# Start-up rework: layer 0's first norm on TensorE, a deeper shift-weight ring, mask tile moved, start-up work reordered on all engines

A Trainium2 kernel in raw Bass, reviewed for correctness before it was run.

## The reference

~~~python
import math
import jax, jax.numpy as jnp
from jax import lax
import numpy as np
D_MODEL = 1024
BATCH = 1
SEQ = 1024
DEPTH = 2
SSM_WIDTH = D_MODEL // 2
SSM_GROUP = 16
SSM_GROUPS = SSM_WIDTH // SSM_GROUP
SSM_STATE = 64
DT_MIN = 1e-3
DT_MAX = 1e-1
N_HEADS = 8
QK_NOPE = 64
QK_ROPE = 32
QK_DIM = QK_NOPE + QK_ROPE
V_DIM = 64
Q_LORA = 256
KV_LORA = 128
ROPE_BASE = 10000.0
Q_BLOCK = 128
D_FF = -(-8 * D_MODEL // (3 * 256)) * 256
N_MOD = 6
EPS = 1e-6
IN_SIZES = (SSM_WIDTH, Q_LORA, KV_LORA, QK_ROPE, D_MODEL, D_MODEL)
IN_COLS = SSM_WIDTH + Q_LORA + KV_LORA + QK_ROPE + 2 * D_MODEL
kernel_name = "hybrid_s5_mla_adaln_trunk"
def rms_norm(x, g):
    xf = x.astype(jnp.float32)
    y = xf * lax.rsqrt(jnp.mean(xf * xf, axis=-1, keepdims=True) + EPS)
    return (y * g.astype(jnp.float32)).astype(x.dtype)
def rope(x, cos, sin):
    x1, x2 = jnp.split(x, 2, axis=-1)
    return jnp.concatenate([x1 * cos - x2 * sin, x2 * cos + x1 * sin], axis=-1)
def _ssm_combine(left, right):
    a1r, a1i, b1r, b1i = left
    a2r, a2i, b2r, b2i = right
    return (a2r * a1r - a2i * a1i,
            a2r * a1i + a2i * a1r,
            a2r * b1r - a2i * b1i + b2r,
            a2r * b1i + a2i * b1r + b2i)
def s5_mixer(u, a_re, a_im, log_dt, b_re, b_im, c_re, c_im, d_skip, w_glu, b_glu):
    f32 = jnp.float32
    bsz, L, _ = u.shape
    dt = jnp.exp(log_dt.astype(f32))[:, None]
    ar = a_re.astype(f32)
    ai = a_im.astype(f32)
    mag = jnp.exp(ar * dt)
    abar_re = mag * jnp.cos(ai * dt)
    abar_im = mag * jnp.sin(ai * dt)
    den = ar * ar + ai * ai
    nr = abar_re - 1.0
    ni = abar_im
    coef_re = ((nr * ar + ni * ai) / den)[..., None]
    coef_im = ((ni * ar - nr * ai) / den)[..., None]
    br = b_re.astype(f32)
    bi = b_im.astype(f32)
    bbar_re = coef_re * br - coef_im * bi
    bbar_im = coef_re * bi + coef_im * br
    ug = u.reshape(bsz, L, SSM_GROUPS, SSM_GROUP).astype(f32)
    bu_re = jnp.einsum('blgm,gpm->blgp', ug, bbar_re)
    bu_im = jnp.einsum('blgm,gpm->blgp', ug, bbar_im)
    a_seq_re = jnp.broadcast_to(abar_re[None, None], (1, L, SSM_GROUPS, SSM_STATE))
    a_seq_im = jnp.broadcast_to(abar_im[None, None], (1, L, SSM_GROUPS, SSM_STATE))
    _, _, h_re, h_im = lax.associative_scan(
        _ssm_combine, (a_seq_re, a_seq_im, bu_re, bu_im), axis=1)
    y = (jnp.einsum('blgp,gmp->blgm', h_re, c_re.astype(f32))
         - jnp.einsum('blgp,gmp->blgm', h_im, c_im.astype(f32))
         + d_skip.astype(f32).reshape(SSM_GROUPS, SSM_GROUP) * ug)
    y = jax.nn.gelu(y.reshape(bsz, L, SSM_WIDTH)).astype(u.dtype)
    return y * jax.nn.sigmoid(y @ w_glu + b_glu)
def mla_mixer(cq_in, ckv_in, kr_in, positions, cos, sin, q_norm_g, w_uq, kv_norm_g, w_uk, w_uv):
    bsz, L, _ = cq_in.shape
    cq = rms_norm(cq_in, q_norm_g)
    q = (cq @ w_uq).reshape(bsz, L, N_HEADS, QK_DIM)
    q = jnp.concatenate([q[..., :QK_NOPE],
                         rope(q[..., QK_NOPE:], cos[:, :, None], sin[:, :, None])], axis=-1)
    ckv = rms_norm(ckv_in, kv_norm_g)
    k_nope = (ckv @ w_uk).reshape(bsz, L, N_HEADS, QK_NOPE)
    v = (ckv @ w_uv).reshape(bsz, L, N_HEADS, V_DIM)
    k_pe = rope(kr_in[:, :, None, :], cos[:, :, None], sin[:, :, None])
    k = jnp.concatenate([k_nope, jnp.broadcast_to(k_pe, (bsz, L, N_HEADS, QK_ROPE))], axis=-1)
    scale = QK_DIM ** -0.5
    nb = L // Q_BLOCK
    qb = q.reshape(bsz, nb, Q_BLOCK, N_HEADS, QK_DIM).transpose(1, 0, 2, 3, 4)
    pb = positions.reshape(bsz, nb, Q_BLOCK).transpose(1, 0, 2)
    neg = jnp.finfo(jnp.float32).min
    def attend_block(args):
        qi, pi = args
        s = jnp.einsum('bqhd,bkhd->bhqk', qi, k).astype(jnp.float32) * scale
        mask = positions[:, None, None, :] <= pi[:, None, :, None]
        p = jax.nn.softmax(jnp.where(mask, s, neg), axis=-1).astype(v.dtype)
        return jnp.einsum('bhqk,bkhd->bqhd', p, v)
    o = lax.map(attend_block, (qb, pb))
    return o.transpose(1, 0, 2, 3, 4).reshape(bsz, L, N_HEADS * V_DIM)
def setup_inputs(seed: int = 0) -> dict:
    key = jax.random.key(seed)
    ks = jax.random.split(key, 32)
    nrm = jax.random.normal
    Lr = DEPTH
    G, P, M = SSM_GROUPS, SSM_STATE, SSM_GROUP
    x = nrm(ks[0], (BATCH, SEQ, D_MODEL), jnp.float32)
    c = nrm(ks[1], (BATCH, D_MODEL), jnp.float32)
    offset = jax.random.randint(ks[2], (BATCH, 1), 0, 4096, dtype=jnp.int32)
    positions = offset + jnp.arange(SEQ, dtype=jnp.int32)[None, :]
    n_idx = jnp.arange(P, dtype=jnp.float32)
    inv2 = 0.5 ** 0.5
    return {
        "x": x,
        "c": c,
        "positions": positions,
        "w_ada": nrm(ks[3], (Lr, D_MODEL, N_MOD * D_MODEL)) * (0.5 * D_MODEL ** -0.5),
        "b_ada": nrm(ks[4], (Lr, N_MOD * D_MODEL)) * 0.01,
        "norm1_g": 1.0 + 0.01 * nrm(ks[5], (Lr, D_MODEL)),
        "w_in": nrm(ks[6], (Lr, D_MODEL, IN_COLS)) * D_MODEL ** -0.5,
        "ssm_a_re": -0.5 * jnp.exp(0.02 * nrm(ks[7], (Lr, G, P))),
        "ssm_a_im": math.pi * n_idx[None, None, :] + 0.01 * nrm(ks[8], (Lr, G, P)),
        "ssm_log_dt": jax.random.uniform(ks[9], (Lr, G), jnp.float32, math.log(DT_MIN), math.log(DT_MAX)),
        "ssm_b_re": nrm(ks[10], (Lr, G, P, M)) * (inv2 * M ** -0.5),
        "ssm_b_im": nrm(ks[11], (Lr, G, P, M)) * (inv2 * M ** -0.5),
        "ssm_c_re": nrm(ks[12], (Lr, G, M, P)) * (inv2 * P ** -0.5),
        "ssm_c_im": nrm(ks[13], (Lr, G, M, P)) * (inv2 * P ** -0.5),
        "ssm_d": nrm(ks[14], (Lr, SSM_WIDTH)),
        "w_glu": nrm(ks[15], (Lr, SSM_WIDTH, SSM_WIDTH)) * SSM_WIDTH ** -0.5,
        "b_glu": nrm(ks[16], (Lr, SSM_WIDTH)) * 0.01,
        "w_a_out": nrm(ks[17], (Lr, SSM_WIDTH, D_MODEL)) * SSM_WIDTH ** -0.5,
        "q_norm_g": 1.0 + 0.01 * nrm(ks[18], (Lr, Q_LORA)),
        "w_uq": nrm(ks[19], (Lr, Q_LORA, N_HEADS * QK_DIM)) * Q_LORA ** -0.5,
        "kv_norm_g": 1.0 + 0.01 * nrm(ks[20], (Lr, KV_LORA)),
        "w_uk": nrm(ks[21], (Lr, KV_LORA, N_HEADS * QK_NOPE)) * KV_LORA ** -0.5,
        "w_uv": nrm(ks[22], (Lr, KV_LORA, N_HEADS * V_DIM)) * KV_LORA ** -0.5,
        "w_b_out": nrm(ks[23], (Lr, N_HEADS * V_DIM, D_MODEL)) * (N_HEADS * V_DIM) ** -0.5,
        "w_out": nrm(ks[24], (Lr, D_MODEL, D_MODEL)) * D_MODEL ** -0.5,
        "norm2_g": 1.0 + 0.01 * nrm(ks[25], (Lr, D_MODEL)),
        "w_gate": nrm(ks[26], (Lr, D_MODEL, D_FF)) * D_MODEL ** -0.5,
        "w_up": nrm(ks[27], (Lr, D_MODEL, D_FF)) * D_MODEL ** -0.5,
        "w_down": nrm(ks[28], (Lr, D_FF, D_MODEL)) * D_FF ** -0.5,
        "final_g": 1.0 + 0.01 * nrm(ks[29], (D_MODEL,)),
    }
def reference(x, c, positions, w_ada, b_ada, norm1_g, w_in, ssm_a_re, ssm_a_im, ssm_log_dt,
              ssm_b_re, ssm_b_im, ssm_c_re, ssm_c_im, ssm_d, w_glu, b_glu, w_a_out,
              q_norm_g, w_uq, kv_norm_g, w_uk, w_uv, w_b_out, w_out, norm2_g,
              w_gate, w_up, w_down, final_g):
    inv_freq = ROPE_BASE ** (-jnp.arange(0, QK_ROPE, 2, dtype=jnp.float32) / QK_ROPE)
    ang = positions.astype(jnp.float32)[..., None] * inv_freq
    cos = jnp.cos(ang).astype(x.dtype)
    sin = jnp.sin(ang).astype(x.dtype)
    split_pts = [int(s) for s in np.cumsum(IN_SIZES)[:-1]]
    c_act = jax.nn.silu(c)
    for l in range(DEPTH):
        mod = (c_act @ w_ada[l] + b_ada[l])[:, None, :]
        sh1, sc1, g1, sh2, sc2, g2 = jnp.split(mod, N_MOD, axis=-1)
        h = rms_norm(x, norm1_g[l]) * (1.0 + sc1) + sh1
        z = h @ w_in[l]
        u, cq_in, ckv_in, kr_in, gate_a, gate_b = jnp.split(z, split_pts, axis=-1)
        y_a = s5_mixer(u, ssm_a_re[l], ssm_a_im[l], ssm_log_dt[l], ssm_b_re[l], ssm_b_im[l],
                       ssm_c_re[l], ssm_c_im[l], ssm_d[l], w_glu[l], b_glu[l]) @ w_a_out[l]
        y_b = mla_mixer(cq_in, ckv_in, kr_in, positions, cos, sin, q_norm_g[l], w_uq[l],
                        kv_norm_g[l], w_uk[l], w_uv[l]) @ w_b_out[l]
        merged = jax.nn.sigmoid(gate_a) * y_a + jax.nn.sigmoid(gate_b) * y_b
        x = x + g1 * (merged @ w_out[l])
        h = rms_norm(x, norm2_g[l]) * (1.0 + sc2) + sh2
        x = x + g2 * ((jax.nn.silu(h @ w_gate[l]) * (h @ w_up[l])) @ w_down[l])
    return rms_norm(x, final_g)
_drawn_inputs = setup_inputs
def setup_inputs(seed=0):
    import zlib
    import numpy as np
    out = dict(_drawn_inputs(seed))
    spreads = {}
    factors = {'b_ada': 4.471,
     'norm1_g': 8.0,
     'ssm_a_re': 64.0,
     'ssm_a_im': 64.0,
     'ssm_log_dt': 64.0,
     'ssm_b_re': 64.0,
     'ssm_b_im': 64.0,
     'ssm_c_re': 64.0,
     'ssm_c_im': 64.0,
     'b_glu': 34.476,
     'q_norm_g': 8.0,
     'kv_norm_g': 8.0,
     'norm2_g': 8.0,
     'final_g': 33.738}
    for name, (base, spread) in spreads.items():
        noise = np.random.default_rng([zlib.crc32(name.encode()), seed]).standard_normal(out[name].shape)
        drawn = base * np.exp(spread * noise) if base else spread * noise
        out[name] = __import__('jax').numpy.asarray(drawn.astype(out[name].dtype))
    for name, factor in factors.items():
        out[name] = (out[name] * factor).astype(out[name].dtype)
    return out
~~~

## The kernel before

This version passed the check below.

Parts that the change does not touch are left out, as marked.

~~~python
from contextlib import ExitStack
import math
import numpy as np
import concourse.bass as bass
from concourse import mybir
from concourse.alu_op_type import AluOpType as ALU
ACT = mybir.ActivationFunctionType
F32 = mybir.dt.float32
F32R = mybir.dt.float32r
BF16 = mybir.dt.bfloat16
I32 = mybir.dt.int32
P = 128
EPS = 1e-6
QK_NOPE, QK_ROPE, V_DIM = 64, 32, 64
QK_DIM = QK_NOPE + QK_ROPE
MASK_UNIT = 2.0 ** 93
TWO_PI_PARTS = (6.28125, 0.0019350051879882812, 3.0199159819567e-07)
ROUND = 12582912.0
MAX_ANGLE = 3.1415925
ROPE_ROWS = 6
CONSTS = 5
SSM_GROUP, SSM_STATE = 16, 64
DVE_CONSTS = 6
# ... lines 24 to 51 left out
def state_space_rows(a_re, a_im, log_dt, b_re, b_im, c_re, c_im, d):
# ... lines 53 to 58 left out
    d_rows = np.tile(d.reshape(depth, groups, SSM_GROUP).transpose(0, 2, 1), (1, P // SSM_GROUP, 1))
# ... lines 60 to 63 left out
def trunk(nc, x, c, positions, pos_q, row_consts, state_space, rope_const, w_first, w_ada, w_in, w_glu, w_a_out, w_uq, w_uk, w_uv,
          w_b_out, w_out, w_gate, w_up, w_down, out):
    DEPTH, _, D = w_ada.shape
    SEQ = x.shape[1]
    KT = D // P
    TT = SEQ // P
    HALF = SEQ // 2
    SSM = w_glu.shape[1]
    G, N_STATE, M = SSM // SSM_GROUP, SSM_STATE, SSM_GROUP
    CH = 8
    NC = SEQ // CH
    Q_LORA, KV_LORA = w_uq.shape[1], w_uk.shape[1]
    HEADS = w_uk.shape[2] // QK_NOPE
    PAIRS = HEADS // 2
    FT = w_gate.shape[2] // P
    CHUNKS = FT // 2
    SPLIT = (0, SSM, SSM + Q_LORA, SSM + Q_LORA + KV_LORA, SSM + Q_LORA + KV_LORA + QK_ROPE)
    assert (D, SEQ, SSM, G, N_STATE, M, Q_LORA, KV_LORA, HEADS) == (1024, 1024, 512, 32, 64, 16, 256, 128, 8)
    assert CH * M == P and FT % 2 == 0 and CHUNKS % 2 == 1
    U_PRE = 0
    U_U = 2
    U_GATE = 6
    U_CKV, U_CQ, U_KR = 22, 23, 25
    LATENTS = ((2,), (0, 1))
    LATENT_ORDER = (2, 0, 1)
    U_HEAD = 26
    U_GLU = 34
    U_MERGE = 36
    U_OUT = 44
    U_FFN = 52
    UNITS = U_FFN + 3 * FT
    assert UNITS % 2 == 0
    xs_dram = nc.dram_tensor("xs_scratch", (P, KT, SEQ), F32, kind="Internal").ap()
    gate_dram = nc.dram_tensor("gate_scratch", (2 * KT, P, SEQ), F32, kind="Internal").ap()
    u_dram = nc.dram_tensor("u_scratch", (P, G, CH, M), F32, kind="Internal").ap()
    y_dram = nc.dram_tensor("y_scratch", (4, P, SEQ), F32, kind="Internal").ap()
    mask_dram = nc.dram_tensor("mask_scratch", (P, TT, SEQ), BF16, kind="Internal").ap()
    rope_dram = nc.dram_tensor("rope_scratch", (2, P, SEQ), F32, kind="Internal").ap()
    c_dram = nc.dram_tensor("c_scratch", (1, D), F32, kind="Internal").ap()
    inv_dram = nc.dram_tensor("inv_scratch", (HEADS, SEQ), F32, kind="Internal").ap()
    ctx = ExitStack()
    with ctx:
# ... lines 106 to 141 left out
        K = 1024
        def place(kib):
            where[0] = zero + kib * K
        place(0)
# ... lines 146 to 184 left out
        assert where[0] <= zero + 96 * K
        place(96)
        o_hi = sb("o_hi", [P, PAIRS, SEQ], F32R)
        o_lo = sb("o_lo", [P, PAIRS, SEQ], F32R)
        bb, bb_sw = b_st, b_sw
        place(12)
        powers = sb("powers", [P, 2, 3, G, 16])
        c_n = sb("c_n", [P, G, M])
# ... lines 193 to 195 left out
        assert where[0] <= zero + 32 * K
        place(96)
        ut = sb("ut", [P, 2, 4, NC])
        yc = sb("yc", [P, CH, 8 * M])
# ... lines 200 to 205 left out
        assert where[0] <= zero + 128 * K
        place(136)
        pw_down = sb("pw_down", [P, 4, G, CH])
        z_tmp = sb("z_tmp", [P, 3, 4, NC])
        g_sb = z_tmp[:, 0, :, :]
        toe_col = sb("toe_col", [P, 4, M])
        shift = sb("shift", [P, P + (CH - 1) * M])
        assert where[0] <= zero + 148 * K
        where[0] = tables_at
# ... lines 215 to 220 left out
        assert where[0] <= tables_at + 24 * K
        place(8)
        yt = sb("yt", [P, 4, SEQ])
        y_lo_a = sb("y_lo_a", [P, 2, SEQ], F32R)
        place(32)
        y_hi = sb("y_hi", [P, 4, SEQ], F32R)
        glu_s = sb("glu_s", [P, 2, SEQ])
        place(140)
        y_lo_b = sb("y_lo_b", [P, 2, SEQ], F32R)
        place(0)
        yg_hi = sb("yg_hi", [P, 4, SEQ], F32R)
        place(128)
        yg_lo = sb("yg_lo", [P, 4, SEQ], F32R)
        m_sum = sb("m_sum", [P, SEQ])
        place(16)
        gl = sb("gl", [P, 2, SEQ])
        m_ab = sb("m_ab", [P, 2, SEQ])
        mg_hi = sb("mg_hi", [P, KT, SEQ], F32R)
        mg_lo = sb("mg_lo", [P, KT, SEQ], F32R)
        place(0)
        hid_hi = sb("hid_hi", [P, 2, 2, SEQ], F32R)
        hid_lo = sb("hid_lo", [P, 2, 2, SEQ], F32R)
        place(128)
        silu = sb("silu", [P, 2, SEQ])
        next_raw = sb("next_raw", [P, 2, 1024])
        next_c = sb("next_c", [P, 1024])
        assert where[0] <= zero + 148 * K
        place(32)
        first_raw = sb("first_raw", [P, 2, D])
        shift_raw = sb("shift_raw", [P, 2, D])
        hi_bias = sb("hi_bias", [P, TT])
        lo_bias = sb("lo_bias", [P, TT])
        pos_i = sb("pos_i", [P, SEQ], I32)
        pos_f = sb("pos_f", [P, SEQ])
        posq_i = sb("posq_i", [P, TT], I32)
        posq_i2 = sb("posq_i2", [P, TT], I32)
        ang = sb("ang", [P, SEQ])
        ang_k = sb("ang_k", [P, SEQ])
        half = sb("half", [P, SEQ])
        sin_t = sb("sin_t", [P, SEQ])
        pos_i2 = sb("pos_i2", [P, SEQ], I32)
        pos_lo = sb("pos_lo", [P, SEQ])
        mask_t = sb("mask_t", [P, 2, SEQ])
        first_c = sb("first_c", [P, D])
        assert where[0] <= zero + 96 * K
        place(32)
        fin = sb("fin", [P, KT, SEQ])
        ps = ctx.enter_context(nc.psum_tensor("ps", [P, 8, 512], F32))
        def pair(b, lo=0, hi=P):
            return ps[lo:hi, b:b + 2, :].rearrange("p a b -> p (a b)")
        credits = []
        def count(name, per_layer, before=0, credit=0):
            counter = Count(ctx.enter_context(nc.semaphore(name)), per_layer, before + credit)
            if credit:
                credits.append((counter, credit))
            return counter
        SLOT = 32 * (UNITS // 2)
# ... lines 278 to 281 left out
        waited = count("waited", 0)
        const_loaded = count("const_loaded", 0)
        x_in_loaded = count("x_in_loaded", 0)
        pool_const = count("pool_const", 0)
        dve_const = count("dve_const", 0)
        act_const = count("act_const", 0)
        angles_ready = count("angles_ready", 0)
        first_loaded = [count("first0_loaded", 0), count("first1_loaded", 0)]
        first_mm = count("first_mm", 0)
        shift_loaded = [count("shift0_loaded", 0), count("shift1_loaded", 0)]
        shift_used = count("shift_used", 0)
        c_stored = count("c_stored", 0)
        c_loaded = count("c_loaded", 32)
        mask_step = count("mask_step", 0)
        mask_sum = count("mask_sum", 0)
        x_spilled = count("x_spilled", 16)
        sq_ready = [count("sq0_ready", 2 * KT), count("sq1_ready", 2 * KT)]
        sq_added = [count("sq0_added", 2 * (KT - 1)), count("sq1_added", 2 * (KT - 1))]
        sq_mm = count("sq_mm", 4)
        std_ready = count("std_ready", 4)
        rstd_ready = count("rstd_ready", 4)
        rb_mm = count("rb_mm", 4)
        rb_ready = count("rb_ready", 4)
# ... lines 305 to 311 left out
        z_act = count("z_act", 8 + 2 * KT)
        tables_ready = count("tables_ready", 0)
        tables_stored = count("tables_stored", 48)
        tables_loaded = count("tables_loaded", 48)
# ... lines 316 to 400 left out
        def apart(eng):
            eng.sem_inc(waited.sem, 1)
        abar_powers = powers[:, :, 0, :, :]
        def raw_slot(n):
# ... lines 405 to 416 left out
        PLAIN = [(lambda t: t, lambda t: t)]
        HEAD = head_pieces(None)
# ... lines 419 to 426 left out
        KR = kr_pieces()
# ... lines 428 to 457 left out
        STEPS = 2 * TT * PAIRS
        U_STEPS = (1, 2, 3, 4, 5, 6, 0, 7)
        QE, KE, QO, VS, KO = range(5)
# ... lines 461 to 475 left out
        def half_cols(t):
            return slice(t * HALF, (t + 1) * HALF)
        def tile_products(pe, s, bank, hi, lo, kts, n_cols=P, col=0, first=True, last=True):
            kts = list(kts)
            view_h = whi[:, s, :].rearrange("p (k n) -> p k n", n=n_cols)
# ... lines 481 to 491 left out
        def _(sp):
            for dst, src in ((cols[:, :, :], row_consts), (rope_sb[:, :], rope_const), (posq_i[:, :], pos_q)):
                sp.dma_start(dst, src).then_inc(const_loaded.sem, 16)
            sp.dma_start(first_c[:, :], c.broadcast_to([P, D])).then_inc(const_loaded.sem, 16)
            sp.dma_start(pos_i[:, :], positions[0].rearrange("(o n) -> o n", o=1).broadcast_to([P, SEQ]))\
                .then_inc(const_loaded.sem, 16)
            def load_ada(l, m, k, number, dst=ada_raw):
                s = k % 2
                if number is not None:
                    sp.wait_ge(ada_used.sem, number)
                    apart(sp)
                sp.dma_start(dst[:, s, :], w_ada[l][m * D + k * P:m * D + (k + 1) * P, :]).then_inc(ada_loaded[s].sem, 16)
            def s5_parameters(l):
                sp.dma_start(s5p[:, :], state_space[l]).then_inc(s5_loaded.sem, 16)
            for k in range(KT):
                sp.dma_start(x_sb[:, k, :], x[k * P:(k + 1) * P, :]).then_inc(x_in_loaded.sem, 16)
            for k in range(KT):
                s = k % 2
                if k >= 2:
                    sp.wait_ge(first_mm.sem, k - 1)
                sp.dma_start(first_raw[:, s, :], w_first[k * P:(k + 1) * P, :]).then_inc(first_loaded[s].sem, 16)
                if k >= 2:
                    sp.wait_ge(shift_used.sem, k - 1)
                sp.dma_start(shift_raw[:, s, :], w_ada[0][k * P:(k + 1) * P, :]).then_inc(shift_loaded[s].sem, 16)
            s5_parameters(0)
            for l in range(DEPTH):
                w_in_l = w_in[l]
                def u_unit(n):
                    src = w_in_l[2 * n * P:(2 * n + 2) * P, 0:SSM]
                    return [(raw[:, n % 2, k * SSM:(k + 1) * SSM], src[k * P:(k + 1) * P, :]) for k in range(2)]
                def tile_unit(n, w, col, kts=KT):
                    src = w[:, col].rearrange("(k p) n -> p k n", p=P)
                    dst = raw[:, n % 2, 0:kts * P].rearrange("p (k n) -> p k n", k=kts)
                    h = kts // 2
                    return [(dst[:, 0:h, :], src[:, 0:h, :]), (dst[:, h:kts, :], src[:, h:kts, :])]
                def gate_unit(u, t):
                    col = SPLIT[4] + t * P
                    load_unit(sp, l, u, tile_unit(u, w_in_l, slice(col, col + P)))
                for t in range(2):
                    gate_unit(U_PRE + t, t)
                for n in range(4):
                    load_unit(sp, l, U_U + n, u_unit(n))
                sp.wait_ge(tables_ready.sem, 1)
                sp.dma_start(mask_dram, mask[:, :, :]).then_inc(tables_stored.sem, 16)
                for side, table in enumerate((tq, tk)):
                    sp.dma_start(rope_dram[side], table[:, :]).then_inc(tables_stored.sem, 16)
                sp.wait_ge(c_stored.sem, 16)
                wait(sp, sq_mm, l, 2)
                apart(sp)
                sp.dma_start(c_bc[:, :], c_dram.broadcast_to([P, D])).then_inc(c_loaded.sem, 16)
# ... lines 542 to 589 left out
                def row_scales(i, head):
# ... lines 591 to 593 left out
                    sp.dma_start(inv_dram[n].rearrange("(t p) -> p t", p=P), row_inv[:, head, :],
                                 allow_slow_non_contiguous=True).then_inc(inv_stored.sem, 16)
                    wait(sp, inv_stored, l, 16 * (n + 1))
                    apart(sp)
# ... lines 598 to 663 left out
                if l + 1 < DEPTH:
                    s5_parameters(l + 1)
                def chunk_units(cc, q, tile, after_first=None):
                    n = U_FFN + 4 + 6 * cc
# ... lines 668 to 698 left out
        def _(pool):
            pool.memset(ident[:, :], 0.0).then_inc(pool_const.sem, 1)
            pool.wait_ge(pool_const.sem, 1)
            pool.affine_select(out=ident[:, :], in_=ident[:, :], compare_op=ALU.not_equal, fill=1.0, base=0,
                               pattern=[[-1, P]], channel_multiplier=1).then_inc(pool_const.sem, 1)
            def add_squares(l, occ, t, k):
                wait(pool, sq_ready[t], l, KT * occ + k + 1)
                if k == 1:
                    wait(pool, sq_mm, l, 2 * occ + t - 1)
                else:
                    wait(pool, sq_added[t], l, (KT - 1) * occ + k - 1)
                total = sq_sum[:, half_cols(t)]
                pool.tensor_tensor(total, sq_ring[:, 2 * t, :] if k == 1 else total, sq_ring[:, 2 * t + k % 2, :],
                                   ALU.add).then_inc(sq_added[t].sem, 1)
            for k in range(1, KT):
                for t in range(2):
                    add_squares(0, 0, t, k)
            for t in range(2):
                split_lo(pool, 0, U_PRE + t)
            for l in range(DEPTH):
                def matrices(b):
                    j, step = b % 2, [9 * b]
                    grp = slice(4 * b, 4 * b + 4)
                    def by_powers(v, powers):
                        return v[:, grp, powers].unsqueeze(3).broadcast_to([P, 4, CH, M])
                    def by_channels(v):
# ... lines 725 to 825 left out
                for n in range(KT - 2):
                    split_lo(pool, l, U_OUT + n + 2)
                    if n:
                        for t in range(2):
                            add_squares(l, 1, t, n)
                add_squares(l, 1, 0, KT - 2)
                add_squares(l, 1, 0, KT - 1)
                split_lo(pool, l, U_FFN)
                add_squares(l, 1, 1, KT - 2)
                split_lo(pool, l, U_FFN + 1)
                add_squares(l, 1, 1, KT - 1)
                apart(pool)
                with pool.Fori(0, CHUNKS - 1) as i:
# ... lines 839 to 842 left out
                for k in range(1, KT):
                    add_squares(l + 1, 0, 0, k)
                for k in range(1, KT):
                    if k == 4 and l + 1 < DEPTH:
                        split_lo(pool, l + 1, U_PRE)
                    add_squares(l + 1, 0, 1, k)
                if l + 1 < DEPTH:
                    split_lo(pool, l + 1, U_PRE + 1)
        @block.tensor
        def _(pe):
            pe.wait_ge(pool_const.sem, 2)
            pe.wait_ge(act_const.sem, 1)
            for k in range(KT):
                pe.wait_ge(first_loaded[k % 2].sem, 16 * (k // 2 + 1))
                for n in range(KT):
                    last = pe.matmul(ps[:, 0, n:n + 1], first_raw[:, k % 2, n * P:(n + 1) * P], c_act[:, k:k + 1],
                                     start=(k == 0 and n == 0), stop=(k == KT - 1), skip_group_check=True)
                last.then_inc(first_mm.sem, 1)
            def mean_squares(l, o):
                occ, half = divmod(o, 2)
                wait(pe, sq_added[half], l, (KT - 1) * (occ + 1))
                for t in range(4 * half, 4 * half + 4):
                    last = pe.matmul(ps[:, 6, t:t + 1], sq_sum[:, t * P:(t + 1) * P], mean_col[:, :],
                                     start=True, stop=True)
                last.then_inc(sq_mm.sem, 1)
            def norm_scale(l, o):
                half = o % 2
                wait(pe, rstd_ready, l, o + 1)
                for t in range(4):
                    last = pe.matmul(ps[:, 4 + half, t * P:(t + 1) * P],
                                     rstd[:, 0, 4 * half + t:4 * half + t + 1].broadcast_to([P, P]), ident[:, 0:P],
                                     start=True, stop=True)
                last.then_inc(rb_mm.sem, 1)
            mean_squares(0, 0)
            norm_scale(0, 0)
            for l in range(DEPTH):
                def early_gate(t, k):
                    if k == 0:
                        unit_ready(pe, l, U_PRE + t)
                        if t:
                            wait(pe, dn_ev, l, -3)
                    wait(pe, h_ready, l, k + 1)
                    last = tile_half(pe, t, (7, 0)[t], 0, h_hi, h_lo, k, k == 0, k == KT - 1)
                    if k == KT - 1:
                        last.then_inc(unit_used.sem, 1)
                for k in range(3):
                    early_gate(0, k)
                early_gate(1, 0)
                early_gate(1, 1)
                early_gate(0, 3)
                mean_squares(l, 1)
                early_gate(1, 2)
                early_gate(0, 4)
                early_gate(0, 5)
                early_gate(1, 3)
                early_gate(0, 6)
                early_gate(0, 7)
                norm_scale(l, 1)
                for k in range(4, KT):
                    early_gate(1, k)
# ... lines 903 to 936 left out
                def batch_states(b):
                    j = b % 2
                    wait(pe, s5_tr_ev, l, 3 * b + 3)
                    for side, mt in enumerate((mt_1, mt_2)):
                        for g in range(4):
                            last = pe.matmul(ps[:, 4 + side, g * P:(g + 1) * P], mt[:, j, g, :], ut[:, j, g, :],
                                             start=True, stop=True)
                    last.then_inc(v12_mm.sem, 1)
                    for g in range(4):
                        last = pe.matmul(ps[:, 6, g * M:(g + 1) * M], be[:, j, g, :, :].rearrange("p j m -> p (j m)"),
                                         c_n[:, 4 * b + g, :], start=True, stop=True)
                    last.then_inc(toe_col_mm.sem, 1)
                def batch_shifts(b):
                    wait(pe, toe_col_done, l, b + 1)
                    for jj in range(CH):
                        lo = (CH - 1 - jj) * M
                        last = pe.matmul(ps[:, 6, jj * 4 * M:(jj + 1) * 4 * M], shift[:, lo:lo + P],
                                         toe_col[:, :, :].rearrange("p g m -> p (g m)"), start=True, stop=True)
                    last.then_inc(toe_mm.sem, 1)
                def batch_outputs(b):
# ... lines 957 to 976 left out
                def s5_part(h):
# ... lines 978 to 980 left out
                    if part == 2 and b >= 2 and b % 2 == 0 and b < 8:
                        channel_rows(b // 2 - 1)
                def half_unit(u, b, half):
                    end = tile_products(pe, u % 2, b, h_hi, h_lo, [(k, k) for k in range(4 * half, 4 * half + 4)],
                                        first=(half == 0), last=(half == 1))
# ... lines 986 to 1045 left out
                def keys(i, t, bank):
                    s = (U_HEAD + 2 * i) % 2
                    products(pe, [ps[:, bank, :]], whi[:, s, 256:384], wlo[:, s, 256:384],
                             [halves(latn_hi, latn_lo, 2)[t]], True, True)[0].then_inc(side_mm.sem, 1)
                def values(i, t, bank):
                    s = (U_HEAD + 2 * i + 1) % 2
# ... lines 1052 to 1213 left out
                first_up(0, 0, (3,))
                mean_squares(l, 3)
                first_up(1, 0, (2,))
                first_up(0, 0, (4,))
# ... lines 1218 to 1236 left out
                wait(pe, hid_ready, l, 2 * last_chunk + 2)
                for half in range(2):
                    for t in range(KT):
                        n, d = 8 * half + t, t // 4
                        if half == 0 and t % 4 == 0:
                            unit_ready(pe, l, UNITS - 2 + d)
                        wait(pe, dn_ev, l, 8 * last_chunk + (n - 3 if n >= 4 else n // 2 - 1))
                        for k in range(2):
                            col = k * 4 * P + (t % 4) * P
                            end = products(pe, [ps[:, n % 4, :]], whi[:, d, col:col + P], wlo[:, d, col:col + P],
                                           [halves(hid_hi[:, 0], hid_lo[:, 0], k)[half]], k == 0, k == 1)
                        end[0].then_inc((unit_used if half and t % 4 == 3 else dn_mm).sem, 1)
                        if half and t == 2:
                            mean_squares(l + 1, 0)
                        if half and t == 4:
                            norm_scale(l + 1, 0)
            mean_squares(DEPTH, 1)
            norm_scale(DEPTH, 1)
        @block.scalar
        def _(act):
# ... lines 1257 to 1259 left out
            act.wait_ge(const_loaded.sem, 16 * CONSTS)
            act.activation(c_act[:, :], cols[:, 0, ROW_C:ROW_C + KT], ACT.Silu).then_inc(act_const.sem, 1)
            act.activation(first_c[:, :], first_c[:, :], ACT.Silu).then_inc(act_const.sem, 1)
            act.wait_ge(act_const.sem, 2)
            act.dma_start(c_dram, first_c[0:1, :]).then_inc(c_stored.sem, 16)
            def square(l, occ, t, k):
                wait(act, sq_added[t], l, (KT - 1) * occ + (max(k - 2, 1) if k >= 2 else 0))
                act.activation(sq_ring[:, 2 * t + k % 2, :], x_sb[:, k, half_cols(t)], ACT.Square)\
                    .then_inc(sq_ready[t].sem, 1)
            def norm_std(l, o):
                t = 4 * (o % 2)
                wait(act, sq_mm, l, o + 1)
                act.activation(std[:, 0, t:t + 4], ps[:, 6, t:t + 4], ACT.Sqrt, bias=eps_col[:, :])\
                    .then_inc(std_ready.sem, 1)
            def norm_rows(l, o):
                wait(act, rb_mm, l, o + 1)
                copy(rb[:, half_cols(o % 2)], ps[:, 4 + o % 2, :]).then_inc(rb_ready.sem, 1)
            def hidden_hi(l, o, k):
                wait(act, t_ready, l, KT * o + k + 1)
                act.activation(h_hi[:, k, half_cols(o % 2)], t_ring[:, k % 4, :], ACT.Identity,
                               bias=mod[:, 3 * (o // 2), k:k + 1]).then_inc(h_hi_done.sem, 1)
            act.wait_ge(x_in_loaded.sem, 16 * KT)
            for k in range(KT):
                for t in range(2):
                    square(0, 0, t, k)
                if k == 0:
                    act.wait_ge(angles_ready.sem, 1)
                    act.activation(sin_t[:, :], ang[:, :], ACT.Sin).then_inc(act_const.sem, 1)
                    act.activation(ang_k[:, :], half[:, :], ACT.Sin).then_inc(act_const.sem, 1)
                act.wait_ge(mask_sum.sem, k + 1)
                act.activation(mask[:, k, :], mask_t[:, k % 2, :], ACT.Relu, bias=lo_bias[:, k:k + 1], scale=MASK_UNIT)\
                    .then_inc(mask_step.sem, 1)
            split_hi(act, 0, U_PRE)
            split_hi(act, 0, U_PRE + 1)
            norm_std(0, 0)
            norm_rows(0, 0)
            for k in range(3):
                hidden_hi(0, 0, k)
            for l in range(DEPTH):
                act.dma_start(xs_dram, x_sb[:, :, :]).then_inc(x_spilled.sem, 16)
                for k in range(3, 6):
                    hidden_hi(l, 0, k)
                norm_std(l, 1)
                for k in range(6, KT):
                    hidden_hi(l, 0, k)
                norm_rows(l, 1)
                for t in range(2):
                    hidden_hi(l, 1, t)
                    wait(act, unit_used, l, U_PRE + t + 1)
                    act.activation(gst[:, t, 0:HALF], ps[:, (7, 0)[t], :], ACT.Sigmoid).then_inc(pre_act.sem, 1)
                    split_hi(act, l, U_U + t)
                for k in range(2, KT):
                    hidden_hi(l, 1, k)
                wait(act, s5_loaded, l, 16)
                act.activation(sm[:, S_DT, :], ldt, ACT.Exp).then_inc(s5_act.sem, 1)
# ... lines 1315 to 1317 left out
                wait(act, s5_dve, l, S5_ANGLES_READY)
                act.activation(trig[:, :, :], sm[:, 0:6, :], ACT.Sin).then_inc(s5_act.sem, 1)
                split_hi(act, l, U_U + 3)
                split_hi(act, l, U_GATE)
# ... lines 1322 to 1449 left out
                for step in range(STEPS + 5):
# ... lines 1451 to 1459 left out
                    if 2 <= step < STEPS + 2:
                        T = step - 2
# ... lines 1462 to 1569 left out
                for k in range(3):
                    last_square(1, k)
                norm_std(l + 1, 0)
                last_square(1, 3)
                if l + 1 < DEPTH:
                    split_hi(act, l + 1, U_PRE)
                last_square(1, 4)
                norm_rows(l + 1, 0)
                for k in range(3):
                    if l + 1 < DEPTH:
                        hidden_hi(l + 1, 0, k)
                    last_square(1, 5 + k)
                if l + 1 < DEPTH:
                    split_hi(act, l + 1, U_PRE + 1)
            norm_std(DEPTH, 1)
            norm_rows(DEPTH, 1)
        @block.vector
        def _(dve):
            def lo_of(out, value, hi):
                return dve.tensor_tensor(out, value, hi.bitcast(F32), ALU.subtract)
            dve.memset(mean_col[:, :], 1.0 / D).then_inc(dve_const.sem, 1)
            dve.memset(eps_col[:, :], EPS).then_inc(dve_const.sem, 1)
            for rows, v in ((slice(0, 64), -1.0), (slice(64, P), 1.0)):
                dve.memset(sgn[rows, :], v).then_inc(dve_const.sem, 1)
                dve.memset(nsgn[rows, :], -v).then_inc(dve_const.sem, 1)
            for counter, n in credits:
                dve.sem_inc(counter.sem, n)
            def row_products(dst, rows, factors):
                return dve.tensor_tensor_reduce(out=rows, in0=rows, in1=factors, scale=1.0, scalar=0.0,
                                                op0=ALU.mult, op1=ALU.add, accum_out=dst)
            def ada_product(l, n, m, rows=ada_raw, factors=c_bc):
                k = n % KT
                wait(dve, ada_loaded[k % 2], l, 16 * (n // 2 + 1))
                apart(dve)
                row_products(mod[:, m, k:k + 1], rows[:, k % 2, :], factors[:, :]).then_inc(ada_used.sem, 1)
            def modulation(l, n, m, bias):
                wait(dve, ada_used, l, KT * (n + 1))
                apart(dve)
                dve.tensor_tensor(mod[:, m, :], mod[:, m, :], bias, ALU.add).then_inc(mod_ready.sem, 1)
            dve.wait_ge(pool_const.sem, 2)
            dve.wait_ge(act_const.sem, 2)
            dve.wait_ge(dve_const.sem, DVE_CONSTS)
            dve.wait_ge(const_loaded.sem, 16 * CONSTS)
# ... lines 1613 to 1624 left out
            link(dve.tensor_copy(pos_f[:, :], pos_i[:, :]))
            link(dve.tensor_scalar(ang[:, :], pos_f[:, :], rope_sb[:, 0:1], None, ALU.mult))
            reduce_angle(link, ang[:, :], ang_k[:, :], ang[:, :])
            link(dve.tensor_scalar(half[:, :], ang[:, :], 0.5, None, ALU.mult))
            dve.sem_inc(angles_ready.sem, 1)
            link(dve.tensor_scalar(pos_i2[:, :], pos_i[:, :], 16, None, ALU.arith_shift_right))
            link(dve.tensor_scalar(pos_f[:, :], pos_i2[:, :], 65536.0, None, ALU.mult))
            link(dve.tensor_scalar(pos_i2[:, :], pos_i[:, :], 65535, None, ALU.bitwise_and))
            link(dve.tensor_copy(pos_lo[:, :], pos_i2[:, :]))
            link(dve.tensor_scalar(posq_i2[:, :], posq_i[:, :], 16, None, ALU.arith_shift_right))
            link(dve.tensor_scalar(hi_bias[:, :], posq_i2[:, :], 65536.0, None, ALU.mult))
            link(dve.tensor_scalar(posq_i2[:, :], posq_i[:, :], 65535, None, ALU.bitwise_and))
            link(dve.tensor_scalar(lo_bias[:, :], posq_i2[:, :], -MASK_UNIT, None, ALU.mult))
            for k in range(KT):
                if k >= 2:
                    dve.wait_ge(mask_step.sem, k - 1)
                dve.scalar_tensor_tensor(mask_t[:, k % 2, :], pos_f[:, :], hi_bias[:, k:k + 1], pos_lo[:, :],
                                         ALU.subtract, ALU.add).then_inc(mask_sum.sem, 1)
                dve.wait_ge(shift_loaded[k % 2].sem, 16 * (k // 2 + 1))
                row_products(mod[:, 0, k:k + 1], shift_raw[:, k % 2, :], first_c[:, :]).then_inc(shift_used.sem, 1)
            dve.wait_ge(act_const.sem, 4)
            link(dve.tensor_tensor(ang_k[:, :], ang_k[:, :], ang_k[:, :], ALU.mult))
            link(dve.tensor_scalar(ang_k[:, :], ang_k[:, :], -2.0, 1.0, ALU.mult, ALU.add))
            link(dve.tensor_scalar(tq[:, :], ang_k[:, :], rope_sb[:, 1:2], rope_sb[:, 3:4], ALU.mult, ALU.add))
            link(dve.scalar_tensor_tensor(tq[:, :], sin_t[:, :], rope_sb[:, 2:3], tq[:, :], ALU.mult, ALU.add))
            link(dve.tensor_scalar(tk[:, :], ang_k[:, :], rope_sb[:, 4:5], None, ALU.mult))
            link(dve.scalar_tensor_tensor(tk[:, :], sin_t[:, :], rope_sb[:, 5:6], tk[:, :], ALU.mult, ALU.add))
            dve.wait_ge(mask_step.sem, KT)
            dve.sem_inc(tables_ready.sem, 1)
            dve.wait_ge(shift_used.sem, KT)
            dve.tensor_tensor(mod[:, 0, :], mod[:, 0, :], cols[:, 0, ROW_B_ADA:ROW_B_ADA + KT], ALU.add)\
                .then_inc(mod_ready.sem, 1)
            dve.wait_ge(first_mm.sem, KT)
            dve.tensor_tensor(mod[:, 1, :], ps[:, 0, 0:KT], cols[:, 0, ROW_B_ADA + KT:ROW_B_ADA + 2 * KT], ALU.add)\
                .then_inc(mod_ready.sem, 1)
            dve.wait_ge(mod_ready.sem, 2)
            dve.scalar_tensor_tensor(a1[:, :], mod[:, 1, :], 1.0, cols[:, 0, ROW_N1:ROW_N1 + KT], ALU.add, ALU.mult)\
                .then_inc(a1_ready.sem, 1)
            def norm_inverse(l, o):
                t = 4 * (o % 2)
                wait(dve, std_ready, l, o + 1)
                dve.reciprocal(rstd[:, 0, t:t + 4], std[:, 0, t:t + 4]).then_inc(rstd_ready.sem, 1)
            def hidden_scaled(l, o, k):
                cols_ = half_cols(o % 2)
# ... lines 1669 to 1673 left out
            def hidden_lo(l, o, k):
                if k + 1 < KT:
                    hidden_scaled(l, o, k + 1)
                cols_ = half_cols(o % 2)
                wait(dve, h_hi_done, l, KT * o + k + 1)
                dve.scalar_tensor_tensor(h_lo[:, k, cols_], t_ring[:, k % 4, :], mod[:, 3 * (o // 2), k:k + 1],
                                         h_hi[:, k, cols_].bitcast(F32), ALU.add, ALU.subtract).then_inc(h_ready.sem, 1)
            wait(dve, a1_ready, 0, 0)
            dve.wait_ge(c_stored.sem, 16)
            norm_inverse(0, 0)
            hidden_scaled(0, 0, 0)
            for k in range(2):
                hidden_lo(0, 0, k)
            for l in range(DEPTH):
                dve.tensor_copy(pcol[:, :], cols[:, l, :]).then_inc(pcol_ready.sem, 1)
                wait(dve, pcol_ready, l, 1)
                n_s5 = [0]
                def s5(inst, linked=True):
                    inst.then_inc(s5_dve.sem, 1)
                    n_s5[0] += 1
                    if linked:
                        wait(dve, s5_dve, l, n_s5[0])
                for k in range(2, 6):
                    hidden_lo(l, 0, k)
                norm_inverse(l, 1)
                for k in range(6, KT):
                    hidden_lo(l, 0, k)
# ... lines 1701 to 1820 left out
                n_rot = [0]
                def rot(inst, linked=True):
                    inst.then_inc(rot_step.sem, 1)
                    n_rot[0] += 1
# ... lines 1825 to 1846 left out
                def latent_rms(side):
                    wait(dve, lat_std, l, side + 1)
                    dve.reciprocal(rstd[:, side, :], std[:, side, :]).then_inc(lat_rstd.sem, 1)
                def latent(n):
                    a, side = LATENT_ORDER[n], (n + 1) // 2
# ... lines 1852 to 1894 left out
                def head_scale(i, head):
                    wait(dve, p_exp, l, 2 * TT * i + TT * (head + 1))
                    if i:
                        wait(dve, inv_stored, l, 16 * (2 * (i - 1) + head + 1))
                    dve.reciprocal(row_inv[:, head, :], row_sum[:, head, :]).then_inc(p_inv.sem, 1)
                for t in range(2):
                    query_rotated(QE, 0, t, t)
                for t in range(2):
                    key_lo(KE, 0, t, 2 + t)
                for step in range(STEPS + 5):
# ... lines 1905 to 1915 left out
                    if 2 <= step < STEPS + 2:
                        T = step - 2
# ... lines 1918 to 2065 left out
WEIGHTS = ("w_ada", "w_in", "w_glu", "w_a_out", "w_uq", "w_uk", "w_uv", "w_b_out", "w_out", "w_gate", "w_up", "w_down")
def kernel(**inputs):
# ... lines 2068 to 2085 left out
    args = [nc.dram_tensor(name, a.shape, mybir.dt.from_np(a.dtype), kind="ExternalInput").ap()
            for name, a in arrays.items()]
    out = nc.dram_tensor("out", arrays["in_x"].shape, F32, kind="ExternalOutput").ap()
# ... lines 2089 to 2092 left out
~~~

## The change

The change shortens the start of the kernel. Squares of x for the first norm go straight from `sq_ring` into TensorE, which accumulates their means in PSUM over the eight feature tiles, instead of GpSimd summing them first. The shift weights get four buffers instead of two, paid for by moving `mask_t` to another part of SBUF. ScalarE and VectorE work is reordered so that the norm's square root, reciprocal and row broadcast overlap the last mask rows and shift products.

~~~diff
--- before.py
+++ after.py
@@ -246,9 +246,9 @@
         next_c = sb("next_c", [P, 1024])
         assert where[0] <= zero + 148 * K
         place(32)
         first_raw = sb("first_raw", [P, 2, D])
-        shift_raw = sb("shift_raw", [P, 2, D])
+        shift_raw = sb("shift_raw", [P, 4, D])
         hi_bias = sb("hi_bias", [P, TT])
         lo_bias = sb("lo_bias", [P, TT])
         pos_i = sb("pos_i", [P, SEQ], I32)
         pos_f = sb("pos_f", [P, SEQ])
@@ -259,11 +259,12 @@
         half = sb("half", [P, SEQ])
         sin_t = sb("sin_t", [P, SEQ])
         pos_i2 = sb("pos_i2", [P, SEQ], I32)
         pos_lo = sb("pos_lo", [P, SEQ])
-        mask_t = sb("mask_t", [P, 2, SEQ])
         first_c = sb("first_c", [P, D])
         assert where[0] <= zero + 96 * K
+        place(12)
+        mask_t = sb("mask_t", [P, 2, SEQ])
         place(32)
         fin = sb("fin", [P, KT, SEQ])
         ps = ctx.enter_context(nc.psum_tensor("ps", [P, 8, 512], F32))
         def pair(b, lo=0, hi=P):
@@ -287,9 +288,9 @@
         act_const = count("act_const", 0)
         angles_ready = count("angles_ready", 0)
         first_loaded = [count("first0_loaded", 0), count("first1_loaded", 0)]
         first_mm = count("first_mm", 0)
-        shift_loaded = [count("shift0_loaded", 0), count("shift1_loaded", 0)]
+        shift_loaded = [count(f"shift{n}_loaded", 0) for n in range(4)]
         shift_used = count("shift_used", 0)
         c_stored = count("c_stored", 0)
         c_loaded = count("c_loaded", 32)
         mask_step = count("mask_step", 0)
@@ -509,12 +510,11 @@
                 s = k % 2
                 if k >= 2:
                     sp.wait_ge(first_mm.sem, k - 1)
                 sp.dma_start(first_raw[:, s, :], w_first[k * P:(k + 1) * P, :]).then_inc(first_loaded[s].sem, 16)
-                if k >= 2:
-                    sp.wait_ge(shift_used.sem, k - 1)
-                sp.dma_start(shift_raw[:, s, :], w_ada[0][k * P:(k + 1) * P, :]).then_inc(shift_loaded[s].sem, 16)
-            s5_parameters(0)
+                if k >= 4:
+                    sp.wait_ge(shift_used.sem, k - 3)
+                sp.dma_start(shift_raw[:, k % 4, :], w_ada[0][k * P:(k + 1) * P, :]).then_inc(shift_loaded[k % 4].sem, 16)
             for l in range(DEPTH):
                 w_in_l = w_in[l]
                 def u_unit(n):
                     src = w_in_l[2 * n * P:(2 * n + 2) * P, 0:SSM]
@@ -528,8 +528,10 @@
                     col = SPLIT[4] + t * P
                     load_unit(sp, l, u, tile_unit(u, w_in_l, slice(col, col + P)))
                 for t in range(2):
                     gate_unit(U_PRE + t, t)
+                if l == 0:
+                    s5_parameters(0)
                 for n in range(4):
                     load_unit(sp, l, U_U + n, u_unit(n))
                 sp.wait_ge(tables_ready.sem, 1)
                 sp.dma_start(mask_dram, mask[:, :, :]).then_inc(tables_stored.sem, 16)
@@ -709,11 +711,8 @@
                     wait(pool, sq_added[t], l, (KT - 1) * occ + k - 1)
                 total = sq_sum[:, half_cols(t)]
                 pool.tensor_tensor(total, sq_ring[:, 2 * t, :] if k == 1 else total, sq_ring[:, 2 * t + k % 2, :],
                                    ALU.add).then_inc(sq_added[t].sem, 1)
-            for k in range(1, KT):
-                for t in range(2):
-                    add_squares(0, 0, t, k)
             for t in range(2):
                 split_lo(pool, 0, U_PRE + t)
             for l in range(DEPTH):
                 def matrices(b):
@@ -852,8 +851,21 @@
         def _(pe):
             pe.wait_ge(pool_const.sem, 2)
             pe.wait_ge(act_const.sem, 1)
             for k in range(KT):
+                for half in range(2):
+                    pe.wait_ge(sq_ready[half].sem, k + 1)
+                    for t in range(4 * half, 4 * half + 4):
+                        last = pe.matmul(ps[:, 6, t:t + 1], sq_ring[:, 2 * half + k % 2, (t - 4 * half) * P:(t - 4 * half + 1) * P],
+                                         mean_col[:, :], start=(k == 0 and t == 0), stop=(k == KT - 1),
+                                         skip_group_check=True)
+                        if t % 4 == 2 and k:
+                            last_read = last
+                    if k == KT - 1:
+                        last_read.then_inc(sq_added[half].sem, 1)
+                        last.then_inc(sq_mm.sem, 1)
+                    elif k:
+                        last.then_inc(sq_added[half].sem, 1)
                 pe.wait_ge(first_loaded[k % 2].sem, 16 * (k // 2 + 1))
                 for n in range(KT):
                     last = pe.matmul(ps[:, 0, n:n + 1], first_raw[:, k % 2, n * P:(n + 1) * P], c_act[:, k:k + 1],
                                      start=(k == 0 and n == 0), stop=(k == KT - 1), skip_group_check=True)
@@ -872,9 +884,8 @@
                     last = pe.matmul(ps[:, 4 + half, t * P:(t + 1) * P],
                                      rstd[:, 0, 4 * half + t:4 * half + t + 1].broadcast_to([P, P]), ident[:, 0:P],
                                      start=True, stop=True)
                 last.then_inc(rb_mm.sem, 1)
-            mean_squares(0, 0)
             norm_scale(0, 0)
             for l in range(DEPTH):
                 def early_gate(t, k):
                     if k == 0:
@@ -889,9 +900,10 @@
                     early_gate(0, k)
                 early_gate(1, 0)
                 early_gate(1, 1)
                 early_gate(0, 3)
-                mean_squares(l, 1)
+                if l:
+                    mean_squares(l, 1)
                 early_gate(1, 2)
                 early_gate(0, 4)
                 early_gate(0, 5)
                 early_gate(1, 3)
@@ -1278,24 +1290,28 @@
                 wait(act, t_ready, l, KT * o + k + 1)
                 act.activation(h_hi[:, k, half_cols(o % 2)], t_ring[:, k % 4, :], ACT.Identity,
                                bias=mod[:, 3 * (o // 2), k:k + 1]).then_inc(h_hi_done.sem, 1)
             act.wait_ge(x_in_loaded.sem, 16 * KT)
+            for t in range(2):
+                square(0, 0, t, 0)
+            act.wait_ge(angles_ready.sem, 1)
+            act.activation(sin_t[:, :], ang[:, :], ACT.Sin).then_inc(act_const.sem, 1)
+            act.activation(ang_k[:, :], half[:, :], ACT.Sin).then_inc(act_const.sem, 1)
             for k in range(KT):
-                for t in range(2):
-                    square(0, 0, t, k)
-                if k == 0:
-                    act.wait_ge(angles_ready.sem, 1)
-                    act.activation(sin_t[:, :], ang[:, :], ACT.Sin).then_inc(act_const.sem, 1)
-                    act.activation(ang_k[:, :], half[:, :], ACT.Sin).then_inc(act_const.sem, 1)
+                if k + 1 < KT:
+                    for t in range(2):
+                        square(0, 0, t, k + 1)
+                else:
+                    norm_std(0, 0)
                 act.wait_ge(mask_sum.sem, k + 1)
                 act.activation(mask[:, k, :], mask_t[:, k % 2, :], ACT.Relu, bias=lo_bias[:, k:k + 1], scale=MASK_UNIT)\
                     .then_inc(mask_step.sem, 1)
+            norm_rows(0, 0)
             split_hi(act, 0, U_PRE)
+            hidden_hi(0, 0, 0)
+            hidden_hi(0, 0, 1)
             split_hi(act, 0, U_PRE + 1)
-            norm_std(0, 0)
-            norm_rows(0, 0)
-            for k in range(3):
-                hidden_hi(0, 0, k)
+            hidden_hi(0, 0, 2)
             for l in range(DEPTH):
                 act.dma_start(xs_dram, x_sb[:, :, :]).then_inc(x_spilled.sem, 16)
                 for k in range(3, 6):
                     hidden_hi(l, 0, k)
@@ -1634,24 +1650,34 @@
             link(dve.tensor_scalar(posq_i2[:, :], posq_i[:, :], 16, None, ALU.arith_shift_right))
             link(dve.tensor_scalar(hi_bias[:, :], posq_i2[:, :], 65536.0, None, ALU.mult))
             link(dve.tensor_scalar(posq_i2[:, :], posq_i[:, :], 65535, None, ALU.bitwise_and))
             link(dve.tensor_scalar(lo_bias[:, :], posq_i2[:, :], -MASK_UNIT, None, ALU.mult))
-            for k in range(KT):
+            def mask_rows(k):
                 if k >= 2:
                     dve.wait_ge(mask_step.sem, k - 1)
                 dve.scalar_tensor_tensor(mask_t[:, k % 2, :], pos_f[:, :], hi_bias[:, k:k + 1], pos_lo[:, :],
                                          ALU.subtract, ALU.add).then_inc(mask_sum.sem, 1)
-                dve.wait_ge(shift_loaded[k % 2].sem, 16 * (k // 2 + 1))
-                row_products(mod[:, 0, k:k + 1], shift_raw[:, k % 2, :], first_c[:, :]).then_inc(shift_used.sem, 1)
+            def shift_rows(k):
+                dve.wait_ge(shift_loaded[k % 4].sem, 16 * (k // 4 + 1))
+                row_products(mod[:, 0, k:k + 1], shift_raw[:, k % 4, :], first_c[:, :]).then_inc(shift_used.sem, 1)
+            for k in range(4):
+                mask_rows(k)
+                shift_rows(k)
+            mask_rows(4)
             dve.wait_ge(act_const.sem, 4)
             link(dve.tensor_tensor(ang_k[:, :], ang_k[:, :], ang_k[:, :], ALU.mult))
             link(dve.tensor_scalar(ang_k[:, :], ang_k[:, :], -2.0, 1.0, ALU.mult, ALU.add))
             link(dve.tensor_scalar(tq[:, :], ang_k[:, :], rope_sb[:, 1:2], rope_sb[:, 3:4], ALU.mult, ALU.add))
             link(dve.scalar_tensor_tensor(tq[:, :], sin_t[:, :], rope_sb[:, 2:3], tq[:, :], ALU.mult, ALU.add))
             link(dve.tensor_scalar(tk[:, :], ang_k[:, :], rope_sb[:, 4:5], None, ALU.mult))
             link(dve.scalar_tensor_tensor(tk[:, :], sin_t[:, :], rope_sb[:, 5:6], tk[:, :], ALU.mult, ALU.add))
-            dve.wait_ge(mask_step.sem, KT)
-            dve.sem_inc(tables_ready.sem, 1)
+            for k in range(4, KT):
+                shift_rows(k)
+                if k + 1 < KT:
+                    mask_rows(k + 1)
+                if k == KT - 2:
+                    dve.wait_ge(std_ready.sem, 1)
+                    dve.reciprocal(rstd[:, 0, 0:4], std[:, 0, 0:4]).then_inc(rstd_ready.sem, 1)
             dve.wait_ge(shift_used.sem, KT)
             dve.tensor_tensor(mod[:, 0, :], mod[:, 0, :], cols[:, 0, ROW_B_ADA:ROW_B_ADA + KT], ALU.add)\
                 .then_inc(mod_ready.sem, 1)
             dve.wait_ge(first_mm.sem, KT)
@@ -1679,12 +1705,13 @@
                 dve.scalar_tensor_tensor(h_lo[:, k, cols_], t_ring[:, k % 4, :], mod[:, 3 * (o // 2), k:k + 1],
                                          h_hi[:, k, cols_].bitcast(F32), ALU.add, ALU.subtract).then_inc(h_ready.sem, 1)
             wait(dve, a1_ready, 0, 0)
             dve.wait_ge(c_stored.sem, 16)
-            norm_inverse(0, 0)
             hidden_scaled(0, 0, 0)
             for k in range(2):
                 hidden_lo(0, 0, k)
+            dve.wait_ge(mask_step.sem, KT)
+            dve.sem_inc(tables_ready.sem, 1)
             for l in range(DEPTH):
                 dve.tensor_copy(pcol[:, :], cols[:, l, :]).then_inc(pcol_ready.sem, 1)
                 wait(dve, pcol_ready, l, 1)
                 n_s5 = [0]
~~~

## The check

The check is the build for the chip, then a run in the instruction-level simulator with its race detector on. The run must end, and the outputs must be finite and agree with the reference within bounds. The ways it can end:

A. it passes
B. a data race: two accesses to the same memory (SBUF, PSUM or DRAM) that nothing orders, a PSUM bank conflict among them
C. a semaphore race: a wait that different increments can meet, or an increment or clear that is not ordered with a wait and can change what the wait sees
D. deadlock or hang: instructions wait on each other for ever, whether the build finds the cycle, the simulator stops, or the run times out
E. NaN or inf turns up in an output or on the way
F. wrong values: finite, but they differ from the reference by more than the check allows
G. a read of memory that was never written or still holds another tile's data, or an access out of bounds
H. the build refuses the kernel: no space, an operand or instruction that the hardware rules do not allow, or a check of the builder such as low-precision accumulation
I. the chip stops the program with an error

## The review, before the run

**PSUM bank 6, the riskiest part.** The new PE loop accumulates all eight columns of `ps[:, 6, t:t + 1]`. At k = 7 the half-0 group ends with `last.then_inc(sq_mm.sem, 1)`. PE then goes straight on to half 1, waiting only for `sq_ready[1] >= 8`, and writes columns 4 to 7 of the same bank.

ScalarE's `norm_std(0, 0)` waits for `sq_mm >= o + 1 = 1` and reads `ps[:, 6, 0:4]`. Its `square(0, 0, 1, 7)` precedes that read in program order, so PE may already be cleared for half 1. Nothing puts the four half-1 matmuls before or after the read.

The columns are disjoint, but the bank and all four quadrants are shared. The Trainium skill's PSUM page says a TensorE write and a ScalarE read of one bank and quadrant collide even at different addresses. The old code was ordered: `mean_squares(l, 1)` came after `norm_scale(l, 0)`, which waits for `rstd_ready`, which follows `std_ready`. Waiting for `sq_mm >= 2` would close the gap.

If PE is the later engine, ScalarE is already parked on `sq_mm`. The read then starts while half 1 runs.

**`mean_col`, a second doubt.** VectorE writes it and signals `dve_const`. PE waits only on `pool_const`, `act_const` and `sq_ready`. Previously the read was covered through `angles_ready`: ScalarE's later squares fed GpSimd's sums, which fed PE.

Now PE reads `mean_col` at k = 0 after `sq_ready >= 1`. That square comes before `act.wait_ge(angles_ready.sem, 1)`. Unless the three omitted lines at the top of the scalar block wait on `dve_const`, nothing orders this read after the memset.

**Accumulation.** `start=(k == 0 and t == 0)` clears the bits of the whole bank, since M = 128 covers all quadrants. Columns 1 to 7 therefore overwrite at k = 0 and add afterwards. Bank 0 already used this pattern. Indices and the 1/D factor match the old means.

**`sq_added` and `sq_ring`.**
- PE increments each half at k = 1..6 and once more at k = 7, which gives 7 = KT - 1, so later bases hold.
- `square` k waits for `max(k-2, 1)`, which is PE's read of slot k - 2 or later. Safe.
- The last increment sits on the third matmul. Reuse of slot 1 at occ 1 is still ordered, because ScalarE has waited for `sq_mm >= 2` in `norm_std(0, 1)`.
- GpSimd's increments start only after squares that waited for 7, so the two producers do not mix.
- `sq_mm` reaches 2 and `if l:` skips the old half-1 call. Counts match.

**Shift ring.** Load k waits for `shift_used >= k - 3`, the product that read the same slot. Each of the four semaphores has one DMA in flight, and the wait `16 * (k // 4 + 1)` fits.

**Mask ring.** `mask_rows(k)` waits for `mask_step >= k - 1`, so Relu k - 2 has finished with the slot.

**Deadlock.** VectorE issues mask 7 (needs `mask_step >= 6`) before it waits for `std_ready`. `norm_std` needs Relu 6 and PE's k = 7 squares, which need `first_raw` 6 but not `rstd`. `norm_scale` needs only `rstd_ready`. `hidden_scaled` runs one tile ahead of ScalarE. No cycle.

**Space and overlays.** The 32 KiB region still totals about 60 KiB, below 96. `mask_t` takes 12 to 20 KiB. Some of the declarations there are not shown; later S5 tiles reuse it much later. If `t_ring` lies there, `rb_ready` follows the last Relu on ScalarE, provided `hidden_scaled` waits on it. `h_hi` and `h_lo` follow `first_mm`, `shift_used`, `c_stored` and, through `rb_ready`, the last Relu.

**Tables.** `tables_ready` still follows `mask_step >= KT` and the linked `tq` and `tk` writes. The later `s5_parameters(0)` keeps its own semaphore.

**Numerics.** Eight fp32 accumulations in PSUM replace GpSimd sums. No concern.

Least trust: `norm_std(0, 0)` reading bank 6 against PE's half-1 matmuls at k = 7.

Chances: A 0.24, B 0.65, C 0.02, D 0.02, E 0.01, F 0.02, G 0.02, H 0.02, I 0.00.

Forecast: B

## The result

The version failed with a data race.

~~~text
PsumBankConflict: PSUM bank conflict (core 0): Activation READ(ps) and the earlier PE WRITE(ps) both use PSUM bank 6, partitions 0-31, and nothing orders them: the earlier instruction is PE instruction #120 and engine Activation is only synchronized with PE instructions through #116. Two engines may not access one 2048-byte PSUM bank within the same 32-partition quadrant at the same time, reads included and whether or not their bytes overlap (here partitions 0-127 on PE and 0-127 on Activation): the bank is one single-ported RAM per partition and the hardware does not arbitrate. On trn2 the NEFF runs to completion and NRT reports TRAINIUM_NC_ERROR_TYPE_PSUM_COLLISION (NRT_EXEC_COMPLETED_WITH_ERR, code 1004), a colliding read can return corrupted data and a colliding Activation or DVE write is mostly dropped; measured for every pairing of a PE write, an Activation read or write and a DVE read or write in one block, clean across quadrants and across banks. Order the two with a semaphore wait, or put them on different banks. (neuron-cc's scheduler fences such pairs, in a pass concourse does not run; Tile serializes the accesses to each PSUM bank.)
Prior Instruction I-2677 :  PE Matmult out=[dt.float32@ps_set+3079:[[4096, 128], [1, 1]]] in=[dt.float32@columns_50_set:[[4, 128], [1, 1]], dt.float32@sq_ring_85_set+1920:[[2048, 128], [1, 128]]] start_tensor_calc=False stop_tensor_calc=True tile_size=(128, 128) tile_position=(0, 0)  update:S[sq_mm]++1
Current Instruction I-18592 : ACT Activation wait:S[sq_mm]>=1 out=[dt.float32@std_58_set:[[16, 128], [1, 4]]] in=[dt.float32@ps_set+3072:[[4096, 128], [1, 4]], dt.float32@columns_50_set+1:[[4, 128], [1, 1]], 1, 0] func=ActivationFunctionType.Sqrt  update:S[std_ready]++1
~~~

## The repair

A later version passed the same check. Against the failing version:

~~~diff
--- before.py
+++ after.py
@@ -1295,18 +1295,19 @@
                 square(0, 0, t, 0)
             act.wait_ge(angles_ready.sem, 1)
             act.activation(sin_t[:, :], ang[:, :], ACT.Sin).then_inc(act_const.sem, 1)
             act.activation(ang_k[:, :], half[:, :], ACT.Sin).then_inc(act_const.sem, 1)
             for k in range(KT):
                 if k + 1 < KT:
                     for t in range(2):
                         square(0, 0, t, k + 1)
                 else:
+                    wait(act, sq_mm, 0, 2)
                     norm_std(0, 0)
                 act.wait_ge(mask_sum.sem, k + 1)
                 act.activation(mask[:, k, :], mask_t[:, k % 2, :], ACT.Relu, bias=lo_bias[:, k:k + 1], scale=MASK_UNIT)\
                     .then_inc(mask_step.sem, 1)
             norm_rows(0, 0)
             split_hi(act, 0, U_PRE)
             hidden_hi(0, 0, 0)
             hidden_hi(0, 0, 1)
             split_hi(act, 0, U_PRE + 1)
~~~

## Why

**The fault.** The new PE loop accumulates the first norm's mean squares of both sequence halves in bank 6. At k = 7 the half-0 columns end with `last.then_inc(sq_mm.sem, 1)`. PE then enters the half-1 trip with only one wait, `pe.wait_ge(sq_ready[half].sem, k + 1)`, and issues four more matmuls into `ps[:, 6, t:t + 1]` for t = 4 to 7. Nothing there waits for ScalarE to have read the first half.

ScalarE calls `norm_std(0, 0)` in its last mask trip. The wait inside, `wait(act, sq_mm, l, o + 1)`, asks for `sq_mm >= 1`, which is the half-0 increment. It then reads `ps[:, 6, t:t + 4]` with t = 0. The half-1 squares that release PE are already issued by then, because `square(0, 0, t, k + 1)` for k = 6 covers both halves. The four half-1 matmuls can therefore run before, during or after the read.

**The message, counted out.** Each PE trip over k issues 8 square matmuls and 8 `first_raw` matmuls.
- Trips 0 to 6 make 112. At k = 7, half 0 gives #113 to #116 and half 1 gives #117 to #120. This counts matmuls from one and agrees with the tool: ScalarE is synchronized through #116, the matmul with the first `sq_mm` increment, and the conflicting write is #120.
- `ps_set+3079` is 6 × 512 + 7, that is bank 6, column 7.
- `sq_ring_85_set+1920` is 3 × 512 + 384, that is slot 3 (half 1, odd k) and t = 7.
- The ScalarE side reads `ps_set+3072`, four columns, after `S[sq_mm]>=1`.

The columns are disjoint. The conflict is over the bank and all four quadrants, which both instructions cover.

**Why the earlier version was ordered.** `mean_squares(l, 1)` stood after `norm_scale(0, 0)` in PE's program. `norm_scale` waits for `rstd_ready`, which follows VectorE's reciprocal, which waits for `std_ready`, which ScalarE raises after its read. The change moved the half-1 writes ahead of that chain and kept the old threshold of 1.

**The repair.** One line, `wait(act, sq_mm, 0, 2)`, before `norm_std(0, 0)`. The second `sq_mm` increment sits on the t = 7, k = 7 matmul, the last of the loop to write bank 6. Matmuls complete in program order, so the read starts after all eight columns are final.

The other direction was already closed. PE's next instructions after the loop's `first_raw` matmuls (bank 0) are those of `norm_scale(0, 0)`, which waits for the reciprocal of this very read. The later `norm_std(0, 1)` reads columns 4 to 7, and `norm_scale(l, 1)` waits for its result before PE goes on to the later bank-6 matmuls shown in `batch_states`.

The line cures the race: it adds a real semaphore order. It cannot deadlock, because PE's half-1 matmuls need only squares that ScalarE issued earlier and `first_raw` work that does not depend on this read. The repair changes nothing else. The accumulation flags, the rings, the moved `mask_t` and the VectorE order stayed as they were and passed.

**Not settled.** The message gives no times, so it does not show whether the accesses overlapped in the simulator. The passing repair leaves the `mean_col` ordering untouched, so that was not a fault for this check; which omitted line orders it is not shown.

## On a chip

It could do harm on a chip. The Trainium skill's PSUM page reports that a TensorE write and a ScalarE read of one bank and quadrant, even at disjoint columns, raise `PSUM_COLLISION` (status 1004) and that a colliding read mostly returns wrong data, which here would feed the first norm's scale. Whether the two would overlap in time for this kernel was not run.

## The review in hindsight

The review named the fault exactly and forecast the right letter. The deciding step was comparing what `sq_mm >= 1` covers with what PE does next: "Nothing puts the four half-1 matmuls before or after the read." It then judged by bank and quadrant instead of by column, and traced how the old placement of `mean_squares(l, 1)` after `norm_scale(l, 0)` had supplied the order. Its proposed remedy, a wait for `sq_mm >= 2`, is the repair that passed.

The second doubt, over `mean_col`, was stated conditionally on the omitted scalar lines. The repaired version passed with that part unchanged, so it was not a fault, and the review was right to rank it second. No real flaw shows in the rest: the counts for `sq_added`, the shift ring and the deadlock walk agree with the repaired version's pass.

## What to carry to other kernels

When PSUM writes are moved earlier in a program, look for the wait chain that their old place gave them, and check each reader's threshold against the last write to the whole bank rather than to its own columns. A semaphore increment placed after part of a bank's matmuls does not license a read on another engine while the same loop goes on writing that bank and quadrant. Here waiting for the last write's increment closed the gap; putting the parts in different banks is another way to look at. In either case, check also that the next writes to the bank are ordered after the read.
